# A change to a kernel

A Trainium2 kernel in Tile. Each change is traced through the code before it is run; then its result is given, and at the end why.

## The inputs

From the reference program:

~~~python
D_MODEL = 1024
BATCH = 1
SEQ = 1024
DEPTH = 1
DEC_BATCH = 8
DEC_SEQ = 1
PAST_LEN = 8192
PAGE_SIZE = 128
D_A = D_MODEL
CHUNK = 128
GW_A = 128
G_A = D_A // GW_A
D_B = D_MODEL
H_B = 16
BW_B = D_B // H_B
CONV_W = 4
C_RG = 8.0
EPS = 1e-6
SPLIT_SIZES = (D_A, D_A, D_A, D_B, D_B, D_MODEL, D_MODEL)
SPLIT_IDX = tuple(int(s) for s in np.cumsum(SPLIT_SIZES)[:-1])
D_IN = int(sum(SPLIT_SIZES))
kernel_name = "hybrid_gmlp_rglru_decoder_step"
_drawn_inputs = setup_inputs
def setup_inputs(seed: int = 0) -> dict:
    key = jax.random.key(seed)
    ks = jax.random.split(key, 24)
    f32 = jnp.float32
    n = lambda k, shape, s: jax.random.normal(k, shape, f32) * s
    a0 = jax.random.uniform(ks[19], (DEPTH, D_B), f32, 0.9, 0.999)
    p = a0 ** (1.0 / C_RG)
    lam = jnp.log(p) - jnp.log1p(-p)
    return {
        "x_prompt": n(ks[0], (BATCH, SEQ, D_MODEL), 1.0),
        "x_sample": n(ks[1], (DEC_BATCH, DEC_SEQ, D_MODEL), 1.0),
        "c_prompt": n(ks[2], (BATCH, D_MODEL), 1.0),
        "c_sample": n(ks[3], (DEC_BATCH, D_MODEL), 1.0),
        "state_rglru_h": n(ks[4], (DEPTH, DEC_BATCH, D_B), 0.5),
        "state_conv": n(ks[5], (DEPTH, DEC_BATCH, CONV_W - 1, D_B), 1.0),
        "w_ada": n(ks[6], (DEPTH, D_MODEL, 3 * D_MODEL), 0.5 * D_MODEL ** -0.5),
        "b_ada": n(ks[7], (DEPTH, 3 * D_MODEL), 0.01),
        "norm_g": 1.0 + n(ks[8], (DEPTH, D_MODEL), 0.05),
        "w_in": n(ks[9], (DEPTH, D_MODEL, D_IN), D_MODEL ** -0.5),
        "v_norm_g": 1.0 + n(ks[10], (DEPTH, D_A), 0.05),
        "w_s": n(ks[11], (DEPTH, G_A, CHUNK, CHUNK), CHUNK ** -0.5),
        "b_s": 1.0 + n(ks[12], (DEPTH, G_A, CHUNK), 0.1),
        "conv_w": n(ks[13], (DEPTH, CONV_W, D_B), CONV_W ** -0.5),
        "conv_b": n(ks[14], (DEPTH, D_B), 0.01),
        "w_rg_a": n(ks[15], (DEPTH, H_B, BW_B, BW_B), BW_B ** -0.5),
        "b_rg_a": n(ks[16], (DEPTH, D_B), 0.01),
        "w_rg_x": n(ks[17], (DEPTH, H_B, BW_B, BW_B), BW_B ** -0.5),
        "b_rg_x": n(ks[18], (DEPTH, D_B), 0.01),
        "lam": lam,
        "w_pa": n(ks[20], (DEPTH, D_A, D_MODEL), D_A ** -0.5),
        "w_pb": n(ks[21], (DEPTH, D_B, D_MODEL), D_B ** -0.5),
        "w_out": n(ks[22], (DEPTH, D_MODEL, D_MODEL), D_MODEL ** -0.5),
        "final_g": 1.0 + n(ks[23], (D_MODEL,), 0.05),
    }
def setup_inputs(seed=0):
    import zlib
    import numpy as np
    out = dict(_drawn_inputs(seed))
    spreads = {}
    factors = {'b_s': 4.782, 'b_rg_a': 31.678, 'b_rg_x': 8.0}
    for name, (base, spread) in spreads.items():
        noise = np.random.default_rng([zlib.crc32(name.encode()), seed]).standard_normal(out[name].shape)
        drawn = base * np.exp(spread * noise) if base else spread * noise
        out[name] = __import__('jax').numpy.asarray(drawn.astype(out[name].dtype))
    for name, factor in factors.items():
        out[name] = (out[name] * factor).astype(out[name].dtype)
    return out
~~~

## The kernel

This version passes the check below. Parts that the changes do not touch are left out, as marked.

~~~python
from contextlib import ExitStack
import concourse.bass as bass
import concourse.tile as tile
from concourse import mybir
from concourse.masks import make_identity
from concourse._compat import with_exitstack
F32 = mybir.dt.float32
F32R = mybir.dt.float32r
AF = mybir.ActivationFunctionType
ALU = mybir.AluOpType
P = 128
D = 1024
KT = D // P
NP = 1024
NS = 8
T = NP + NS
NT = NP // P
CH = T // 3
QW = T // 4
QP = NP // 4
HT = T // 2
HD = 512
NF = 2
EPS = 1e-6
C_RG = 8.0
NSLOT = 36
O_U, O_V, O_GA, O_XB, O_GB, O_ZA, O_ZB = (i * D for i in range(7))
V_SH, V_SC, V_NG, V_CB, V_BE, V_BO, V_LAM, V_CW, V_END = 0, 8, 16, 24, 32, 40, 48, 56, 88
class InOrder:
    def __init__(self, tc, eng, on):
        self.tc, self.eng, self.on = tc, eng, on
    def __getattr__(self, name):
        f = getattr(self.eng, name)
        def call(*args, **kwargs):
            ins = f(*args, **kwargs)
            if self.on[0]:
                self.last = self.tc.keep_in_program_order(ins).ins
            return ins
        return call
# ... lines 40 to 74 left out
):
    nc = tc.nc
    in_order = [False]
    V, A, TE = (InOrder(tc, e, in_order) for e in (nc.vector, nc.scalar, nc.tensor))
    G, S = (InOrder(tc, e, in_order) for e in (nc.gpsimd, nc.sync))
    const = ctx.enter_context(tc.tile_pool(name="const", bufs=1))
    slots = ctx.enter_context(tc.tile_pool(name="slots", bufs=NSLOT))
    sml = ctx.enter_context(tc.tile_pool(name="sml", bufs=2))
    psp = [None]
    drm = ctx.enter_context(tc.tile_pool(name="drm", bufs=1, space=bass.MemoryType.DRAM))
    win = w_in[0]
    wada = w_ada[0]
    def ctile(shape, name, dt=F32):
        return const.tile(shape, dt, tag=name, name=name)
    def slot(name, shape=None, dt=F32):
        t = slots.tile([P, T], dt, tag="s", name=name)
        if shape is None:
            return t[:, 0:T]
        n = 1
        for d in shape[1:]:
            n *= d
        v = t[:, 0:n]
        if len(shape) == 3:
            v = v.rearrange("p (a b) -> p a b", a=shape[1])
        elif len(shape) == 4:
            v = v.rearrange("p (a b c) -> p a b c", a=shape[1], b=shape[2])
        return v
    def bank(name):
        if pairs_of_banks[0]:
            return pair_bank(name)[:, 0, :]
        return psp[0].tile([P, HD], F32, tag="ps", name=name)
    def pair_bank(name):
        return psp[0].tile([P, 2, HD], F32, tag="pp", name=name)
# ... lines 108 to 110 left out
    aux, wst = [None], [None]
    def new_phase(bufs=8):
        phase.close()
        pairs_of_banks[0] = bufs == 4
        psp[0] = phase.enter_context(
            tc.tile_pool(
                name="psp", bufs=bufs, space=bass.MemoryType.PSUM, reuse_waits="tile"
            )
        )
        for pool, name in ((wst, "wst"), (aux, "aux")):
            pool[0] = phase.enter_context(tc.tile_pool(name=name, bufs=4, reuse_waits="tile"))
    new_phase()
    def half_tile(name):
        return aux[0].tile([P, HT], F32, tag="fk", name=name, bufs=5 if pairs_of_banks[0] else 3)
    def tok8(tt):
        return tt // 2 * QW + tt % 2 * P
    def tok(tt):
        return (tt % 4) // 2 * QW + tt % 2 * P
    def split(hi, lo, src, eng=None):
        A.activation(hi, src, AF.Copy)
        (eng or V).tensor_tensor(lo, src, hi.bitcast(F32), ALU.subtract)
    last_w = [None]
    def load_raw(name, shape, parts):
        raw = wst[0].tile(shape, F32, tag="raw", name=f"raw_{name}", bufs=4)
        for dst, src in parts(raw):
            last_w[0] = S.dma_start(out=dst, in_=src).ins
        return raw
    def load_split(name, shape, parts):
        raw = load_raw(name, shape, parts)
        hi = wst[0].tile(shape, F32R, tag="wf", name=f"hi_{name}", bufs=4)
        lo = wst[0].tile(shape, F32R, tag="wf", name=f"lo_{name}", bufs=4)
        split(hi[:], lo[:], raw[:])
        return hi, lo
    def load_w(name, w2d, col):
        return load_split(
            name,
            [P, KT, P],
            lambda r: [(r[:], w2d[:, col : col + P].rearrange("(k p) n -> p k n", p=P))],
        )
# ... lines 150 to 168 left out
    def warm(n):
        for _ in range(n):
            TE.matmul(wup[:, 0:P], ident, ident, start=True, stop=True)
    pre_act = ctile([P, 2], "pre_act")
    A.activation(pre_act, nhalf, AF.Silu)
    def inv_rms(name, ss, rows, n, rs=None):
        ms = sml.tile([P, 8], F32, tag="ms", name=f"ms_{name}", bufs=4)
        if rs is None:
            rs = sml.tile([P, 8], F32, tag="rs", name=f"rs_{name}", bufs=4)
        V.tensor_scalar(ms[:rows, :n], ss, 1.0 / D, EPS, ALU.mult, ALU.add)
        G.tensor_tensor(
            rs[:rows, :n], ms[:rows, :n], nhalf[:rows, 0:1].broadcast_to([rows, n]), ALU.pow
        )
        return rs[:rows, :n]
    crow = sml.tile([72, P], F32, tag="rows", name="crow", bufs=4)
    nc.sync.dma_start(out=crow[0:64, :], in_=c_sample.rearrange("b (k p) -> (b k) p", p=P))
    nc.sync.dma_start(out=crow[64:72, :], in_=c_prompt.rearrange("b (k p) -> (b k) p", p=P))
    def ada_parts(kt, half):
        rows = wada[half * HD : (half + 1) * HD]
        return lambda r: [
            (
                r[:, :, j * P : (j + 1) * P],
                rows[:, j * D + kt * P : j * D + (kt + 1) * P].rearrange("(k p) n -> p k n", p=P),
            )
            for j in range(2)
        ]
    def ada_raw(kt):
        out = []
        for q in range(2):
            if kt < 8:
                raw = slot(f"raw_ada{kt}_{q}", [P, 4, 2 * P])
            else:
                raw = wst[0].tile([P, 4, 2 * P], F32, tag="raw", name=f"raw_ada{kt}_{q}", bufs=4)
            for dst, src in ada_parts(kt, q)(raw):
                last_w[0] = nc.sync.dma_start(out=dst, in_=src).ins
            out.append(raw)
        return out
    adas = {}
    def ada_hi(kt, q):
        hi = wst[0].tile([P, 4, 2 * P], F32R, tag="wf", name=f"hi_ada{kt}_{q}", bufs=4)
        A.activation(hi[:], adar[kt][q][:], AF.Copy)
        adas[kt, q] = [hi]
    def ada_lo(kt, q):
        lo = wst[0].tile([P, 4, 2 * P], F32R, tag="wf", name=f"lo_ada{kt}_{q}", bufs=4)
        V.tensor_tensor(lo[:], adar[kt][q][:], adas[kt, q][0][:].bitcast(F32), ALU.subtract)
        adas[kt, q].append(lo)
    def ada_split(kt, q):
        ada_hi(kt, q)
        ada_lo(kt, q)
# ... lines 218 to 230 left out
    def x_src(tt):
        return x_prompt[0, tt * P : (tt + 1) * P, :] if tt < NT else x_sample[:, 0, :]
    xts = {}
    def x_load(tt):
        if tt in (6, 7):
            xt = aux[0].tile([P, D], F32, tag="x", name=f"x{tt}", bufs=2)
        else:
            xt = slot(f"x{tt}", [P, D])[0 : P if tt < NT else NS]
        xts[tt] = xt
        if tt in (6, 7):
            with tc.issue_after(last_w[0]):
                last_w[0] = nc.sync.dma_start(out=xt, in_=x_src(tt)).ins
        else:
            last_w[0] = nc.sync.dma_start(out=xt, in_=x_src(tt)).ins
    xrs = {}
    def x_sq(tt):
        rows = P if tt < NT else NS
        ss = xrs[tt] = sml.tile([P, 1], F32, tag="ssx", name=f"ssx{tt}", bufs=4)[:rows]
        A.activation(junk[:rows], xts[tt], AF.Square, accum_out=ss)
    def x_ms(tt):
        xrs[tt] = inv_rms(f"x{tt}", xrs[tt], P if tt < NT else NS, 1)
    def x_rms(tt):
        x_sq(tt)
        x_ms(tt)
    def x_scale(tt, eng):
        eng.tensor_scalar(xts[tt], xts[tt], xrs[tt], None, ALU.mult)
    vec = ctile([P, V_END], "vec")
    def vec_load(eng, parts):
        a = parts[0][0]
        e = parts[-1][0] + parts[-1][1].shape[0] // P
        vrow = sml.tile([e - a, P], F32, tag="rows", name=f"vrow{a}", bufs=4)
# ... lines 262 to 282 left out
    def vec_fin(vrow, a, e):
        ps = bank(f"vec{a}")
        TE.transpose(ps[:, 0 : e - a], vrow, ident[0 : e - a, 0 : e - a])
        A.activation(vec[:, a:e], ps[:, 0 : e - a], AF.Copy)
# ... lines 287 to 290 left out
    def wv_raw(kt):
        raw = wvr[kt] = wst[0].tile([P, 2, HD], F32, tag="raw", name=f"raw_wv{kt}", bufs=4)
        for half in range(2):
            c0 = O_V + half * HD
            last_w[0] = nc.sync.dma_start(
                out=raw[:, half], in_=win[kt * P : (kt + 1) * P, c0 : c0 + HD]
            ).ins
# ... lines 298 to 320 left out
    def ada_full(kt, q):
        if q == 0:
            adaps[kt] = bank(f"ada{kt}")
        for k in range(4):
            TE.matmul(
                adaps[kt][0:9, 0 : 2 * P],
                scf[:, 4 * q + k, 0:9],
                adar[kt][q][:, k, :],
                start=(q == 0 and k == 0),
                stop=(q == 1 and k == 3),
            )
    ats = {}
    def ada_at(kt):
        ps = adaps[kt]
        at = ats[kt] = sml.tile([9, 2, P], F32, tag="at", name=f"at{kt}", bufs=1)
        atv = at[:].rearrange("p j n -> p (j n)")
        if kt < NF:
            A.activation(atv, ps[0:9, 0 : 2 * P], AF.Copy)
        else:
            A.activation(atv, ps[32:41, 0 : 2 * P], AF.Copy)
            V.tensor_tensor(atv, ps[0:9, 0 : 2 * P], atv, ALU.add)
    def ada_ss(kt):
        ps, at = adaps[kt], ats[kt]
# ... lines 344 to 356 left out
    def make_ht(kt, t0, n):
        ps = bank(f"ht{kt}_{t0}")
        for j in range(n):
            TE.transpose(ps[:, j * P : (j + 1) * P], xts[t0 + j][:, kt * P : (kt + 1) * P], ident)
        return ps, kt, t0, n
    def h_tile(kt, half):
        if (kt, half) not in h:
            h[kt, half] = slots.tile([P, 2, HT], F32R, tag="s", name=f"h{kt}_{half}")
        return h[kt, half]
    def runs(t0, n):
        if n == 4 and t0 % 4 == 0:
            return [(0, n)]
        out, a = [], t0
        while a < t0 + n:
            b = min(t0 + n, a // 2 * 2 + 2)
            out.append((a - t0, b - a))
            a = b
        return out
    def put_h(ps, kt, t0, n, mid=None, *args):
        a8, s8 = av[:, kt, 8:9], sv[:, kt, 8:9]
        hf = sml.tile([P, HD], F32, tag="hf", name=f"hf{kt}_{t0}", bufs=1)[:, 0 : n * P]
# ... lines 378 to 397 left out
    def make_h(kt, t0, n):
        put_h(*make_ht(kt, t0, n))
# ... lines 400 to 426 left out
    def wv_hi(kt, half):
        t = slot(f"wv{kt}_{half}", [P, 2, HD], F32R)
        wv[kt, half] = (t[:, 0], t[:, 1])
        return t[:, 0], wvr[kt][:, half]
    def wv_lo(kt, half):
        hi, lo = wv[kt, half]
        V.tensor_tensor(lo, wvr[kt][:, half], hi.bitcast(F32), ALU.subtract)
    def wv_split(kt, half):
        A.activation(*wv_hi(kt, half), AF.Copy)
        wv_lo(kt, half)
    def tok_mm(ps, xhl, whl, k, rows, c0, sl, passes=(0, 1, 2)):
        xh, xl = xhl
        wh, wl = whl
        for j in passes:
            a, b = ((xh, wh), (xh, wl), (xl, wh))[j]
            TE.matmul(
                ps[0:rows, 0 : sl.stop - sl.start],
                a[:, c0 : c0 + rows],
                b[:, sl],
                start=(k == 0 and j == 0),
                stop=(k == KT - 1 and j == 2),
            )
    def packed_mm(ps, pk, whl, k, sl):
        for j, b in enumerate(whl):
            TE.matmul(
                ps[0:41, 0 : sl.stop - sl.start],
                pk[:, k, 0:41],
                b[:, sl],
                start=(k == 0 and j == 0),
                stop=(k == KT - 1 and j == 1),
            )
    def unpack(dst, ps, n):
        A.activation(dst, ps[32 : 32 + n, :], AF.Copy)
        V.tensor_tensor(dst, ps[0:n, :], dst, ALU.add)
    h0s = slice(0, HD)
    vps = {}
    def v_mm(kt, tts, half):
        for tt in tts:
            if (tt, half) not in vps:
                vps[tt, half] = bank(f"v{tt}_{half}")
        for j in range(3):
            for tt in tts:
                ht = h[kt, tt // 4]
                hx = (ht[:, 0], ht[:, 1])
                tok_mm(vps[tt, half], hx, wv[kt, half], kt, P, tok(tt), h0s, (j,))
# ... lines 472 to 580 left out
    vd = drm.tile([NP, D], F32, tag="vd", name="vd")
    def v_evac(tt, half, ps, late=False):
        st = half_tile(f"vst{tt}_{half}")[:, 0:HD]
        with tc.high_priority(offset=400 if late else 0):
            V.tensor_copy(st, ps)
            A.activation(junk[:, 0:HD], ps, AF.Square, accum_out=ssv[:, tt, half : half + 1])
        nc.sync.dma_start(out=vd[tt * P : (tt + 1) * P, half * HD : (half + 1) * HD], in_=st)
    vsr = slot("vsr", [P, D])[0:NS]
    def v_tile(tt, half):
        ps = bank(f"v{tt}_{half}")
        for k in range(KT):
            if tt < NT:
                ht = h[k, tt // 4]
                tok_mm(ps, (ht[:, 0], ht[:, 1]), wv[k, half], k, P, tok(tt), h0s)
            else:
                packed_mm(ps, hsp, wv[k, half], k, h0s)
        if tt < NT:
            v_evac(tt, half, ps, True)
        else:
            unpack(vsr[:, half * HD : (half + 1) * HD], ps, NS)
    def ht3(k0):
        ps = bank(f"ht3_{k0}")
        for j in range(4):
            c0 = (k0 + j) * P
            TE.transpose(ps[:, j * P : (j + 1) * P], xts[3][:, c0 : c0 + P], ident)
        for j in range(4):
            put_h(ps[:, j * P : (j + 1) * P], k0 + j, 3, 1)
# ... lines 608 to 640 left out
    def softplus():
# ... lines 642 to 656 left out
        V.tensor_scalar(crg, l3, C_RG, None, ALU.mult)
        V.tensor_scalar(ncrg, l3, -C_RG, None, ALU.mult)
    softplus()
    for tt in (6, 7):
# ... lines 661 to 664 left out
    def spatial_consts():
        ones1 = sml.tile([9, 2, P], F32, tag="at", name="ones1", bufs=1)[0:1, 0]
        G.memset(ones1, 1.0)
        vgr = sml.tile([KT, P], F32, tag="rows", name="vgr", bufs=4)
        w0r = sml.tile([1, KT], F32, tag="w0r", name="w0r", bufs=1)
# ... lines 670 to 689 left out
    HF = {}
    def x_forms(kp):
        a11, a21 = h[kp, 0], h[kp, 1]
        a12, a22 = h[kp + 4, 0], h[kp + 4, 1]
        f1 = slots.tile([P, 2, HT], F32, tag="s", name=f"f1_{kp}")
        f2 = slots.tile([P, 2, HT], F32, tag="s", name=f"f2_{kp}")
        f3 = slots.tile([P, 2, HT], F32, tag="s", name=f"f3_{kp}")
# ... lines 697 to 700 left out
        def form(name, src):
            t = slots.tile([P, 2, HT], F32R, tag="s", name=f"{name}_{kp}")
            split(t[:, 0], t[:, 1], src)
            HF[name, kp] = t
        V.tensor_tensor(f3[:, 0], f1[:, 1], f2[:, 1], ALU.add)
        form("S1", f3[:, 0])
        V.tensor_tensor(f3[:, 1], f3[:, 0], f1[:, 0], ALU.subtract)
        form("S2", f3[:, 1])
        HF["A11", kp], HF["A12", kp], HF["A22", kp] = a11, a12, a22
        def third():
            V.tensor_tensor(f1[:, 1], f1[:, 0], f1[:, 1], ALU.subtract)
            form("S3", f1[:, 1])
        def fourth():
            V.tensor_tensor(f2[:, 0], f2[:, 0], f3[:, 1], ALU.subtract)
            form("S4", f2[:, 0])
        return third, fourth
    ya, yb, mg = [], [], []
    sbs, xbs, scan_out = {}, {}, {}
    conv_out = {}
    def spill(tag):
        return [drm.tile([P, T], F32, tag=f"{tag}{m}", name=f"{tag}{m}") for m in range(KT)]
    yad, ybd, zad, zbd, mbd = (spill(n) for n in ("yad", "ybd", "zad", "zbd", "mbd"))
    NSPLIT = 4
    ybs = [
        drm.tile([P, 2, 2, HT], F32, tag=f"ybs{i}", name=f"ybs{i}") for i in range(NSPLIT)
    ]
    ofm = ctile([P, 20, KT], "ofm")
    def q4(t):
        return t[:, 0:T].rearrange("p (q x) -> p q x", q=4)
    FORMS = ("p1", "p6", "p5", "p2", "p7", "p3", "p4")
    XOF = {"p1": "A11", "p6": "S2", "p5": "S1", "p2": "A12", "p7": "S3", "p3": "S4", "p4": "A22"}
# ... lines 732 to 741 left out
    OPENERS = (units[0], ("B", 1))
    wr, wfs = {}, {}
    def load_unit(u):
        kind, m = u
        out = []
        if kind in "CB":
            w2d = w_pa[0] if u == ("C", 1) else w_pb[0]
            for j in range(2):
                raw = wst[0].tile([P, 2, HD], F32, tag="raw", name=f"raw_{kind}{m}_{j}", bufs=4)
# ... lines 751 to 759 left out
        for j, off in enumerate(pairs[kind]):
            raw = wst[0].tile([P, 2, HD], F32, tag="raw", name=f"raw_{kind}{m}_{j}", bufs=4)
# ... lines 762 to 768 left out
    def sums(u, f):
# ... lines 770 to 772 left out
        if f == ("p4" if first else "p6"):
            t = wst[0].tile([P, 2, HD], F32, tag="wt", name=f"wt_{u[0]}{u[1]}", bufs=1)
            wr[u].append(t)
            eng.tensor_tensor(t[:, 0], ry[:, 0], rx[:, 0], ALU.subtract)
            eng.tensor_tensor(t[:, 1], ry[:, 1], t[:, 0], ALU.subtract)
            if first:
                t4 = half_tile("wt4")[:, 0:HD]
                wr[u].append(t4)
                eng.tensor_tensor(t4, rx[:, 1], t[:, 1], ALU.subtract)
        elif f == "p7":
            eng.tensor_tensor(ry[:, 0], ry[:, 1], ry[:, 0], ALU.subtract)
        elif f == "p4":
            t = wr[u][2]
            eng.tensor_tensor(t[:, 1], rx[:, 1], t[:, 1], ALU.subtract)
    def prep(u, f):
        rx, ry = wr[u][0:2]
        src = {
            "p1": lambda: rx[:, 0],
            "p2": lambda: rx[:, 1],
            "p3": lambda: ry[:, 1],
            "p7": lambda: ry[:, 0],
            "p5": lambda: wr[u][2][:, 0],
            "p6": lambda: wr[u][2][:, 1],
            "p4": lambda: wr[u][3] if u in OPENERS else wr[u][2][:, 1],
        }[f]()
        w = wst[0].tile([P, 2, HD], F32R, tag="wf", name=f"wf_{u[0]}{u[1]}{f}", bufs=3)
        split(w[:, 0], w[:, 1], src)
        wfs[u, f] = w
    def seven(u, f, ps, start):
        w = wfs.pop((u, f))
        for c in range(2):
            sl = slice(c * QW, (c + 1) * QW)
            n = 0
            for kp in range(4):
                x = (YF if u[0] == "B" else HF)[XOF[f], kp]
                ks = slice(kp * P, (kp + 1) * P)
                for a, b in ((0, 0), (0, 1), (1, 0)):
# ... lines 810 to 818 left out
    def h2(t):
        return t.rearrange("p (c x) -> p c x", c=2)
    FIRST = ("p1", "p4", "p2", "p6", "p5", "p7", "p3")
    stages = [
        (u, f)
        for u in units
        for f in ((None,) * 8 if u[0] == "C" else FIRST if u in OPENERS else FORMS)
    ]
    later = []
    side = {}
    def ahead(n, step):
        if n < len(stages) and stages[n][1]:
            step(*stages[n])
    def unit(n0, u, use):
# ... lines 833 to 838 left out
        def copy_out(key, src):
            t[key] = half_tile(f"{key}_{name}")
            A.activation(h2(t[key][:]), src, AF.Copy)
        def evac(f):
            if f == "p1":
                copy_out("s1", va)
            elif f == "p6":
                V.tensor_tensor(vb, vb, h2(t["s1"][:]), ALU.add)
                copy_out("u2", vb)
            elif f == "p5":
                copy_out("p5", vc)
            elif f == "p2":
                use("x", 0, va)
            elif f == "p7":
                V.tensor_tensor(h2(use("y", 1, t["p5"])), vb, h2(t["p5"][:]), ALU.add)
            elif f == "p3":
                V.tensor_tensor(h2(use("y", 0, t["u2"])), vc, h2(t["u2"][:]), ALU.add)
            elif first:
                copy_out("p4", vd_)
            else:
                use("x", 1, vb)
            if first and f == "p7":
                V.tensor_tensor(vb, vb, h2(t["p4"][:]), ALU.add)
                use("x", 1, vb)
        for j, f in enumerate(FIRST if first else FORMS):
            bank_of = {"p1": pa_, "p2": pa_, "p6": pb_, "p7": pb_, "p4": pd_, "p5": pc_, "p3": pc_}
            now = later[:]
            later.clear()
            seven(u, f, bank_of[f], f in ("p1", "p6", "p5") or (first and f == "p4"))
            for step in now:
                step()
            later.append(lambda f=f: evac(f))
            if n0 + j > 0:
                ahead(n0 + j + 2, prep)
# ... lines 873 to 875 left out
    def classical(n0, u, w, ys, use):
        ps = [pair_bank(f"{u[0]}{u[1]}_{q}") for q in range(4)]
        for j in range(8):
# ... lines 879 to 882 left out
            for k in range(4 * part, 4 * part + 4):
                xh, xl = ys(k, q % 2)
                ks = slice(k // 2 * P, k // 2 * P + P)
                for c in range(2):
                    sl = slice(c * QW, (c + 1) * QW)
                    for i, (a, b) in enumerate(((hi, xh), (hi, xl), (lo, xh))):
                        TE.matmul(
                            ps[q][:, c, 0:QW],
# ... lines 891 to 897 left out
            if part:
                later.append(lambda q=q: use(q // 2, q % 2, ps[q][:, :, 0:QW]))
            ahead(n0 + j + 2, prep)
            ahead(n0 + j + 4, sums)
# ... lines 902 to 905 left out
    def use_g(m):
        def use(which, half, src):
            sl = slice(half * HT, (half + 1) * HT)
            if which == "x":
                d = h2(t3s[m][:, sl])
                V.tensor_tensor(d, src, d, ALU.mult)
            else:
                if half == 1:
                    t1s[m] = slot(f"t1_{m}")
                return t1s[m][:, sl]
        return use
    def silu(t):
        A.activation(t, t, AF.Silu)
    def z_store(out, half, d):
        S.dma_start(out=out[:, half * HT : (half + 1) * HT], in_=d[:])
    def z_late(m, step):
        if step == 0:
            z_x(m, 0, zxs.pop(m))
            return
        for half, d in zys[m][step - 1 : step]:
            A.activation(d[:], d[:], AF.Sigmoid)
            later.append(lambda half=half, d=d: z_store(zbd[m], half, d))
    def use_z(m):
        zys[m] = []
        def use(which, half, src):
            if which == "y":
                zys[m].append((half, src))
                return src[:]
            if half == 0:
                zxs[m] = src
            else:
                z_x(m, 1, src)
        return use
    def z_x(m, half, src):
        d = half_tile(f"za{m}_{half}")
        A.activation(h2(d[:]), src, AF.Sigmoid)
        later.append(lambda: z_store(zad[m], half, d))
    def use_r(i):
        def use(which, half, src):
# ... lines 945 to 959 left out
            else:
                if half == 1:
                    scan_out[i, "g"] = slot(f"gr{i}")
                return scan_out[i, "g"][:, half * HT : (half + 1) * HT]
        return use
    vn = {}
    def v_load(g):
        vg = slot(f"vg{g}", [P, NT, P])
        S.dma_start(
            out=vg,
            in_=vd[:, g * P : (g + 1) * P].rearrange("(n p) c -> p n c", p=P),
        )
        wsr = aux[0].tile([P, 3, P], F32, tag="c1", name=f"wsr{g}", bufs=2)
        S.dma_start(out=wsr[:, 0], in_=w_s[0, g])
        for j in (1, 2):
            S.dma_start(out=wsr[:, j], in_=b_s[0, g].partition_broadcast(P))
        vn[g] = {"v": vg, "w": wsr}
    def v_mask(g):
        wsr = vn[g]["w"]
        G.affine_select(
            out=wsr[:, 0],
            in_=wsr[:, 0],
            pattern=[[-1, P]],
            compare_op=ALU.is_ge,
            fill=0.0,
            base=0,
            channel_multiplier=1,
        )
    def v_scale(g):
        vg = vn[g]["v"]
        vf = vg
        V.tensor_tensor(
            vf,
            vf,
            rsv[:].rearrange("p (j o) -> p j o", o=1).broadcast_to([P, NT, P]),
            ALU.mult,
        )
    def v_hi(g):
        vnh = slot(f"vnh{g}", [P, NT, P], F32R)
        A.activation(vnh, vn[g]["v"], AF.Copy)
        vn[g]["h"] = vnh
    def v_lo(g):
        vg, vnh = vn[g]["v"], vn[g]["h"]
        vnl = vn[g]["l"] = slot(f"vnl{g}", [P, NT, P], F32R)
        V.tensor_tensor(vnl, vg, vnh.bitcast(F32), ALU.subtract)
    def v_wst(g):
        wsr = vn[g]["w"]
        ps = pair_bank(f"wst{g}")
        TE.transpose(ps[:, 0, 0:P], wsr[:, 0], ident)
        def fin():
            wsb = aux[0].tile([P, 2, P], F32R, tag="c2", name=f"wsb{g}", bufs=1)
            split(wsb[:, 0], wsb[:, 1], ps[:, 0, 0:P])
            vn[g]["b"] = wsb
        later.append(fin)
    def sp_mm(g, pr):
# ... lines 1015 to 1042 left out
        later.append(fin)
    def y_a(g):
        V.tensor_tensor(t3s[g][:], t3s[g][:], t1s[g][:], ALU.mult)
        later.append(lambda: S.dma_start(out=yad[g], in_=t3s[g]))
    def col(off, i):
        return vec[:, off + i : off + i + 1]
# ... lines 1049 to 1052 left out
    def load_rgconsts():
        strow = sml.tile([64, P], F32, tag="rows", name="strow", bufs=4)
        srow = [sml.tile([96, P], F32, tag="rows", name=f"srow{j}", bufs=4) for j in range(2)]
        scv = state_conv[0].rearrange("b w (k p) -> (b w k) p", p=P)
        with tc.issue_after(last_w[0]):
            nc.sync.dma_start(
                out=strow, in_=state_rglru_h[0].rearrange("b (k p) -> (b k) p", p=P)
            )
            for j in range(2):
                nc.sync.dma_start(out=srow[j], in_=scv[j * 96 : (j + 1) * 96, :])
            nc.sync.dma_start(out=conv_sample[0, :, 0:2, :], in_=state_conv[0, :, 1:3, :])
        rgrows.extend([strow, srow])
    def rg_transposes():
        strow, srow = rgrows
        pss = consts_pair[:, 1]
        TE.transpose(pss[:, 0:64], strow, ident[0:64, 0:64])
        for j in range(2):
            TE.transpose(pss[:, 64 + 96 * j : 160 + 96 * j], srow[j], ident[0:96, 0:96])
# ... lines 1071 to 1074 left out
        def taps(off):
            return (
                vec[:, off : off + KT].rearrange("p (k o) -> p k o", o=1).broadcast_to([P, KT, NS])
            )
# ... lines 1079 to 1085 left out
    def load_rg(i):
        t = rgw[i] = aux[0].tile([P, 4, 64], F32, tag="c1", name=f"rgw{i}", bufs=2)
        for wr_, order in ((w_rg_a, (0, 3)), (w_rg_x, (1, 2))):
            for hd, c in enumerate(order):
                for r in (0, 64):
                    S.dma_start(out=t[r : r + 64, c, :], in_=wr_[0, 2 * i + hd])
    def rg_split(i):
        bdt = aux[0].tile([P, 2, 2 * P], F32R, tag="c3", name=f"bdt{i}", bufs=1)
        split(bdt[:, 0], bdt[:, 1], rgw[i][:].rearrange("p c j -> p (c j)"))
        rgw[i] = [bdt[:, j].rearrange("p (g n) -> p g n", g=2) for j in range(2)]
    def conv(i, half, taps):
        if half == 0 and taps[0] == 0:
            conv_out[i] = [slot(f"xc{i}")]
        xx, xc = xbs[i], conv_out[i][0]
        c0 = half * HD
        d = xc[:, c0 : c0 + HD]
        for k in taps:
            x = xx[:, c0 + k : c0 + k + HD]
            if k == 0:
                A.activation(d, x, AF.Identity, bias=col(V_CB, i), scale=col(V_CW, i))
            else:
                V.scalar_tensor_tensor(d, x, col(V_CW + 8 * k, i), d, ALU.mult, ALU.add)
    def conv_s(i):
        xx, xc = xbs[i], conv_out[i][0]
        V.scalar_tensor_tensor(
            xc[:, NP:T], ofm[:, 12:20, i], col(V_CW + 24, i), pre[:, i, :], ALU.mult, ALU.add
        )
        V.tensor_copy(ofm[:, 1:4, i], xx[:, NP : NP + 3])
    def conv_split(i, hd):
        xc = conv_out[i][0]
        xt = slot(f"x{'eo'[hd]}{i}", dt=F32R)
        conv_out[i].append(xt)
        r, q = (slice(0, 64), slice(64, P))[:: 1 - 2 * hd]
        A.activation(xt[r], xc[r], AF.Copy)
        V.tensor_tensor(xt[q], xc[r], xt[r].bitcast(F32), ALU.subtract)
    gates = {}
    def gate(i, hd, c):
# ... lines 1123 to 1126 left out
        for b in range(2):
            c0 = (2 * c + b) * QW
            for j, wb in enumerate(rgw[i]):
                TE.matmul(
                    ps[:, b, 0:QW],
# ... lines 1132 to 1136 left out
        def fin():
            to = slice(64 * hd, 64 * hd + 64)
            for g in range(2):
                rows = slice(64 * (g ^ hd), 64 * (g ^ hd) + 64)
                A.activation(
                    h2(gates[i][g][to, c * HT : (c + 1) * HT]),
                    ps[rows, :, 0:QW],
                    AF.Sigmoid,
                    bias=vec[rows, (V_BE, V_BO)[hd] + i : (V_BE, V_BO)[hd] + i + 1],
                )
        later.append(fin)
    def chain(i, step):
        xc = conv_out[i][0]
        r, ig = gates[i]
        if step == "tanh":
            scan_out[i] = slot(f"th{i}")
            A.activation(scan_out[i], r, AF.Tanh, scale=crg[:, i : i + 1])
            return
        th = scan_out[i]
        if step == "in":
            V.tensor_tensor(ig[:], ig[:], xc[:], ALU.mult)
        elif step == "exp":
            A.activation(r, r, AF.Exp, scale=ncrg[:, i : i + 1])
        elif step == "sq":
            sq = scan_out[i, "sq"] = slot(f"sq{i}")
            A.activation(sq, r, AF.Square)
        elif step == "mul":
            sq = scan_out[i, "sq"]
            V.scalar_tensor_tensor(th[:], sq[:], 1.0, th[:], ALU.add, ALU.mult)
        elif step == "sqrt":
            A.activation(th, th, AF.Sqrt)
        elif step == "gin":
            V.tensor_tensor(ig[:], th[:], ig[:], ALU.mult)
        elif step == "scan":
            V.tensor_tensor_scan(th[:, 0:NP], r[:, 0:NP], ig[:, 0:NP], 0.0, ALU.mult, ALU.add)
        elif step == "end":
            V.tensor_tensor(th[:, NP:T], r[:, NP:T], h0v[:, i, :], ALU.mult)
            V.tensor_tensor(th[:, NP:T], th[:, NP:T], ig[:, NP:T], ALU.add)
            V.tensor_copy(ofm[:, 0:1, i], th[:, NP - 1 : NP])
            V.tensor_copy(ofm[:, 4:12, i], th[:, NP:T])
    def y_rnn(i):
        gr, th = scan_out[i, "g"], scan_out[i]
        g4 = q4(gr)
        V.tensor_tensor(
            g4[:, :, 0:QP], g4[:, :, 0:QP], th[:, 0:NP].rearrange("p (q x) -> p q x", q=4), ALU.mult
        )
        V.tensor_tensor(
            g4[:, :, QP:QW], g4[:, :, QP:QW], th[:, NP:T].rearrange("p (q x) -> p q x", q=4), ALU.mult
        )
        if i < KT - 1:
            later.append(lambda: S.dma_start(out=ybd[i], in_=gr))
    def y_hi(i):
        A.activation(scan_out[i][:].bitcast(F32R), scan_out[i, "g"], AF.Copy)
        S.dma_start(out=ybs[i][:, :, 0, :], in_=h2(scan_out[i][:]))
    def y_lo(i):
        gr = scan_out[i, "g"]
        V.tensor_tensor(scan_out[i][:], gr, scan_out[i], ALU.subtract)
        S.dma_start(out=ybs[i][:, :, 1, :], in_=h2(scan_out[i][:]))
    YA, YF, yraw, ysum = {}, {}, {}, {}
    def ya_tile(k, half):
        t = YA[k, half] = slots.tile([P, 2, HT], F32R, tag="s", name=f"yp{k}_{half}")
        if k % 2 == 0 and half == 0:
            YF["A11", k // 2] = t
        elif k % 2:
            YF[("A12", "A22")[half], k // 2] = t
        return t
    def yb_parts(k):
        for half in range(2):
            G.dma_start(out=ya_tile(k, half), in_=ybs[k][:, half])
    def yb_raw(k):
        yraw[k] = slot(f"ybr{k}")
        S.dma_start(out=yraw[k], in_=ybd[k])
    def yb_split(k):
        for half in range(2):
            t = ya_tile(k, half)
            split(t[:, 0], t[:, 1], yraw[k][:, half * HT : (half + 1) * HT])
    def y_sums(kp, step=None):
        x, y = yraw[2 * kp], yraw[2 * kp + 1]
        x0, x1, y0, y1 = x[:, 0:HT], x[:, HT:T], y[:, 0:HT], y[:, HT:T]
        todo = (
            (y1, x1, y1, ALU.add),
            (x1, x0, x1, ALU.subtract),
            (x0, y1, x0, ALU.subtract),
            (y0, y0, x0, ALU.subtract),
        )
        for args in todo if step is None else todo[step : step + 1]:
            V.tensor_tensor(*args)
    ysd = [[drm.tile([P, T], F32, tag=f"ysd{p}{j}", name=f"ysd{p}{j}") for j in range(2)] for p in range(3)]
    def y_early(kp, step):
        if step == 0:
            yb_raw(2 * kp)
            yraw[2 * kp + 1] = scan_out[2 * kp + 1, "g"]
        elif step < 5:
            y_sums(kp, step - 1)
        else:
            for j in range(2):
                S.dma_start(out=ysd[kp][j], in_=yraw.pop(2 * kp + j))
    def y_late(kp):
        for j in range(2):
            t = ysum[2 * kp + j] = slot(f"ysr{2 * kp + j}")
            S.dma_start(out=t, in_=ysd[kp][j])
    def y_form(kp, name):
        x, y = ysum[2 * kp], ysum[2 * kp + 1]
        src = {"S1": y[:, HT:T], "S2": x[:, 0:HT], "S3": x[:, HT:T], "S4": y[:, 0:HT]}[name]
        t = YF[name, kp] = slots.tile([P, 2, HT], F32R, tag="s", name=f"y{name}_{kp}")
        split(t[:, 0], t[:, 1], src)
    sbt = {}
    def sb_load(m, halves_):
        if halves_:
            for half in range(2):
                t = sbt[m, half] = half_tile(f"sb{m}_{half}")[:]
                S.dma_start(out=t, in_=zbd[m][:, half * HT : (half + 1) * HT])
            return
        t = slot(f"sb{m}")
        S.dma_start(out=t, in_=zbd[m])
        for half in range(2):
            sbt[m, half] = t[:, half * HT : (half + 1) * HT]
    def pb_put(m, half, src):
        d = sbt[m, half]
        V.tensor_tensor(h2(d), src, h2(d), ALU.mult)
        later.append(lambda: S.dma_start(out=mbd[m][:, half * HT : (half + 1) * HT], in_=d))
    def use_b(u):
        def use(which, half, src):
            if which == "x":
                pb_put(2 * u, half, src)
                return None
            later.append(lambda: pb_put(2 * u + 1, half, h2(src[:])))
            return src[:]
        return use
    def do_states(_, w):
        pso = [bank(f"pso{j}") for j in range(2)]
        orow = [sml.tile([96, P], F32, tag="rows", name=f"orow{j}", bufs=4) for j in range(2)]
        ofv = ofm[:].rearrange("p q k -> p (q k)")
        for j, (a, n) in enumerate(((0, 96), (96, 64))):
            TE.transpose(pso[j][0:n, 0:P], ofv[:, a : a + n], ident)
            A.activation(orow[j][0:n, :], pso[j][0:n, 0:P], AF.Copy)
# ... lines 1273 to 1285 left out
    def do_gate(k, w):
        if k == 0:
            pg.extend((bank("pg0"), bank("pg1")))
        for j, wj in enumerate(w):
            for half in range(2):
                TE.matmul(
# ... lines 1292 to 1297 left out
        if k == KT - 1:
            gsm = gts["s"] = slot("gsm", [P, D])[0:9]
            gbc = gts["p"] = slot("gbc", [P, D])
            grow = drm.tile([1, D], F32, tag="grow", name="grow")
# ... lines 1302 to 1308 left out
    def y_load(name, src, out, k):
        yr = slot(f"{name}r{k}")
        S.dma_start(out=yr, in_=src[k])
        out.append(yr)
    def y_split(name, out, k):
        yh, yl = slot(f"{name}h{k}", dt=F32R), slot(f"{name}l{k}", dt=F32R)
        split(yh, yl, out[k])
        out[k] = (yh, yl)
    pat = {}
    def pa_load(m):
        sa, mb = slot(f"sa{m}"), slot(f"mb{m}")
        S.dma_start(out=sa, in_=zad[m])
        S.dma_start(out=mb, in_=mbd[m])
        pat[m] = sa, mb
        mg.append((slot(f"mgh{m}", dt=F32R), slot(f"mgl{m}", dt=F32R)))
# ... lines 1324 to 1353 left out
    wsrc = {"pa": (w_pa[0], 0)}
    todo = list(ops)
    loaded = []
    ready = {}
    def fetch_load():
        if not todo:
            return
        kind, i = todo.pop(0)
        if kind == "gate":
            raw = load_raw(
                f"gate{i}", [P, D], lambda r: [(r[:], wada[i * P : (i + 1) * P, 2 * D : 3 * D])]
            )
        else:
            w2d, off = wsrc[kind]
            raw = load_raw(
                f"{kind}{i}",
                [P, KT, P],
                lambda r: [
                    (r[:], w2d[:, i * P : (i + 1) * P].rearrange("(k p) n -> p k n", p=P))
                ],
            )
        loaded.append((kind, i, raw))
    def fetch_split():
        if not loaded:
            return
        kind, i, raw = loaded.pop(0)
        if kind == "gate":
            hi, lo = (slot(f"gw{i}_{j}", [P, D], F32R) for j in range(2))
        elif i == 2:
            hi, lo = (slot(f"pa{i}_{j}", [P, KT, P], F32R) for j in range(2))
        else:
            hi, lo = (
                wst[0].tile([P, KT, P], F32R, tag="wf", name=f"{kind}{i}_{j}", bufs=4) for j in range(2)
# ... lines 1387 to 1390 left out
    new_phase(bufs=4)
    load_unit(units[0])
    for kp in range(3):
        for step in x_forms(kp):
# ... lines 1395 to 1399 left out
    v_tile(3, 1)
    for t, step in enumerate(x_forms(3)):
        side.setdefault(1 + t, []).append(step)
    consts_pair = pair_bank("consts")
    spatial_consts()
    do_rgconsts()
    ssv1 = ctile([P, NT], "ssv1")
    V.tensor_tensor(ssv1, ssv[:, :, 0], ssv[:, :, 1], ALU.add)
    rsv = ctile([P, NT], "rsv")
    inv_rms("v", ssv1[:], P, NT, rsv)
    G.tensor_tensor(vgb, vsr, vgb, ALU.mult)
    nc.sync.dma_start(out=chunk_v_sample[0, :, 0, :], in_=vgb)
    load_rg(0)
    def do(f, *args):
        return lambda: f(*args)
    def at(t, f, *args):
        side.setdefault(t, []).append(do(f, *args))
    def silu_of(tiles, k):
        silu(tiles[k] if tiles is t1s else tiles[k, "g"])
    EARLY = (27, 28, 29, 30, 31)
    def recurrent(i):
        n = pos["R", i]
        at(n + 5, conv, i, 0, (0, 1))
        at(n + 6, conv, i, 0, (2, 3))
        at(n + 6, rg_split, i)
        at(n + 7, conv, i, 1, (0, 1, 2))
        at(n + 8, conv, i, 1, (3,))
        at(n + 8, conv_s, i)
        at(n + 8, conv_split, i, 0)
        at(n + 10, gate, i, 0, 0)
        at(n + 9, conv_split, i, 1)
        at(n + 11, gate, i, 0, 1)
        at(n + 12, gate, i, 1, 0)
        at(n + 13, gate, i, 1, 1)
        last = i + 1 == KT
        at(n + 15 + 4 * last, silu_of, scan_out, i)
        if i > 0:
            at(n + 15 + 4 * last, silu_of, t1s, i - 1)
            if not last:
                at(n + 17, y_a, i - 1)
        steps = ("tanh", "in", "exp", "sq", "mul", "sqrt", "gin", "scan", "end")
        last = i + 1 == KT
        when = (14, 15, 15, 16, 17, 17, 18, 19, 20) if last else (14, 15, 16, 17, 18, 18, 19, 20, 22)
        for t, step in zip(when, steps):
            at(n + t, chain, i, step)
        at(n + 23 - 2 * last, y_rnn, i)
        if i < NSPLIT:
            at(n + 24, y_hi, i)
            at(n + 25, y_lo, i)
        if i in (1, 3, 5):
            at(n + 24, y_early, i // 2, 0)
            for step, t in enumerate(EARLY):
                at(n + t, y_early, i // 2, 1 + step)
        if i + 1 < KT:
            at(n + 9, load_rg, i + 1)
    def spatial(g, n):
        at(n - 9, v_load, g)
        at(n - 7, v_mask, g)
        at(n - 7, v_wst, g)
        at(n - 7, v_scale, g)
        at(n - 6, v_hi, g)
        at(n - 5, v_lo, g)
        at(n - 3, sp_mm, g, 0)
        at(n - 2, sp_mm, g, 1)
    for i in range(KT):
        recurrent(i)
        spatial(i, pos["G", i] + 5 * (i + 1 == KT))
        for step in range(3):
            at(pos["Z", i] + 5 + step, z_late, i, step)
    cw = {}
    def w_split(u, j):
        hi, lo = (slot(f"w{u[0]}{u[1]}_{j}_{p}", [P, 2, HD], F32R) for p in range(2))
        split(hi, lo, wr[u][j][:])
        cw.setdefault(u, []).append((hi, lo))
    c = pos["C", 0]
    for k in range(NSPLIT):
        at(c - 6 + k // 2, yb_parts, k)
    at(c - 4, yb_raw, 4)
    at(c - 4, yb_raw, 5)
    at(c - 3, yb_raw, 6)
    at(c - 3, w_split, ("C", 0), 0)
    at(c - 2, w_split, ("C", 0), 1)
    at(c - 1, yb_split, 4)
    at(c, yb_split, 5)
    at(c, yraw.__setitem__, 7, None)
    side[c][-1] = lambda: yraw.__setitem__(7, scan_out[KT - 1, "g"])
    at(c + 1, yb_split, 6)
    at(c + 2, yb_split, 7)
    at(c, y_a, KT - 2)
    at(c + 1, silu_of, t1s, KT - 1)
    at(c + 3, y_a, KT - 1)
    at(c - 1, y_late, 0)
    at(c, y_late, 1)
    at(c + 2, y_late, 2)
    at(c + 9, y_sums, 3)
    at(c + 9, lambda: ysum.update({k: yraw[k] for k in (6, 7)}))
    for kp, t in ((0, 2), (1, 4), (2, 6), (3, 9)):
        for name, t in (("S2", t), ("S1", t + 1), ("S3", t + 1 + kp % 2), ("S4", t + 2)):
            at(c + t, y_form, kp, name)
    for m in range(2):
        at(c + 2, sb_load, m, True)
    for m in range(2, KT):
        at(pos["B", m // 2] + 0, sb_load, m, False)
    d = pos["C", 1]
    for k, (a, b) in enumerate(
        ((-9, -7), (-8, -6), (-6, -4), (-5, -3), (-4, -2), (-3, -1), (-2, 0), (-1, 1))
    ):
        at(d + a, y_load, "ya", yad, ya, k)
        at(d + b, y_split, "ya", ya, k)
    at(d - 2, w_split, ("C", 1), 0)
    at(d - 1, w_split, ("C", 1), 1)
    for m in range(2):
        at(d + 2, pa_load, m)
    at(d + 2, fetch_load)
    at(d + 5, fetch_split)
    users = {"R": use_r, "Z": use_z, "G": use_g, "B": use_b}
    for n, u in enumerate(units):
        if n == 0:
            in_order[0] = True
        if n + 1 < len(units):
            load_unit(units[n + 1])
        if u == ("C", 0):
            classical(
                pos[u],
                u,
                cw[u],
                lambda k, half: (YA[k, half][:, 0], YA[k, half][:, 1]),
                lambda j, half, src: pb_put(j, half, src),
            )
        elif u == ("C", 1):
            classical(
                pos[u],
                u,
                cw[u],
                lambda k, half: [y[:, half * HT : (half + 1) * HT] for y in ya[k]],
                lambda j, half, src: pa_put(j, half, src),
            )
        else:
            unit(pos[u], u, users[u[0]](u[1]))
    for step in later:
# ... lines 1540 to 1544 left out
    def wo_load(k):
        raw = load_raw(f"wo{k}", [P, D], lambda r: [(r[:], w_out[0][k * P : (k + 1) * P, :])])
        hi, lo = slot(f"woh{k}", [P, D], F32R), slot(f"wol{k}", [P, D], F32R)
        split(hi[:], lo[:], raw[:])
        wo[k] = (hi, lo)
    acts = {"pa": do_pa, "gate": do_gate}
    for kind, i in ops:
# ... lines 1552 to 1554 left out
        if (kind, i) == ("pa", 3):
            do_states(0, None)
        if (kind, i) == ("pa", KT - 1):
            for k in range(2):
                wo_load(k)
        acts[kind](i, ready.pop((kind, i), None))
    gbc, gsm = gts["p"], gts["s"]
    for k in range(2, KT):
# ... lines 1563 to 1566 left out
    def y_dst(tt):
        return y_prompt[0, tt * P : (tt + 1) * P, :] if tt < NT else y_sample[:, 0, :]
    def halves(step):
        return [slice(c, c + step) for c in range(0, D, step)]
    xr, ssq = {}, {}
    def residual(tt, ps, sl, n):
        rows = P if tt < NT else NS
        if tt not in xr:
            xr[tt] = aux[0].tile([P, D], F32, tag="xr", name=f"xr{tt}", bufs=3)[0:rows]
            with tc.issue_after(last_w[0]):
                nc.sync.dma_start(out=xr[tt], in_=x_src(tt))
            ssq[tt] = sml.tile([P, 4], F32, tag="sso", name=f"sso{tt}", bufs=4)
# ... lines 1579 to 1590 left out
        if n == 0:
            V.tensor_scalar(ss[:, 3:4], ss[:, 0:1], D * EPS, None, ALU.add)
        if sl.stop < D:
            if n > 0:
                V.tensor_tensor(ss[:, 3:4], ss[:, 3:4], ss[:, n : n + 1], ALU.add)
        else:
            ms = sml.tile([P, 1], F32, tag="ms", name=f"ms_o{tt}", bufs=4)[0:rows]
            rs = sml.tile([P, 1], F32, tag="rs", name=f"rs_o{tt}", bufs=4)[0:rows]
# ... lines 1599 to 1602 left out
    def finish(tt):
        rs = ssq[tt]
        c = 640
        V.tensor_scalar(xr[tt][:, 0:c], xr[tt][:, 0:c], rs, None, ALU.mult)
        A.activation(xr[tt][:, c:D], xr[tt][:, c:D], AF.Copy, scale=rs)
        for sl in (slice(0, c), slice(c, D)) if tt < NT else (slice(0, D),):
            nc.sync.dma_start(out=y_dst(tt)[:, sl], in_=xr[tt][:, sl])
# ... lines 1610 to 1635 left out
_INS = [
# ... lines 1637 to 1640 left out
_OUTS = [
# ... lines 1642 to 1644 left out
def kernel(**inputs):
# ... lines 1646 to 1648 left out
    nc = bacc.Bacc("TRN2", target_bir_lowering=False, num_devices=1)
    arrays, args = {}, []
    for name in _INS:
        a = np.ascontiguousarray(inputs[name])
        arrays[f"in_{name}_dram"] = a
        args.append(
            nc.dram_tensor(
# ... lines 1656 to 1658 left out
    for i, shape in enumerate(_OUTS):
        args.append(nc.dram_tensor(f"out_{i}_dram", shape, F32, kind="ExternalOutput").ap())
    with tile.TileContext(nc) as tc:
        tile_hybrid_step(tc, *args)
    r = run_bass_kernel_spmd(nc, [arrays], core_ids=[0])
    return tuple(r.results[0][f"out_{i}_dram"] for i in range(len(_OUTS)))
~~~

## The check

Each version is built for the chip and then run in the instruction-level simulator with its race detector on. The run must end, and the outputs must be finite and agree with the reference within bounds. A version can fail by a data race, a semaphore race, a deadlock, NaN or inf, wrong values, a read of memory that it has not written, or a refusal by the build. The simulator fills memory that was never written with NaN and refuses most reads of bytes that still belong to an earlier tile. Tile gives a tile its slot at its first write; tiles of one tag take their slots in the order in which the code first writes them, while other ready work may be reordered; a deadlock over slots is found when the kernel is built.

## Change 1, to the kernel above

~~~diff
--- before.py
+++ after.py
@@ -1192,7 +1192,7 @@
         gr = scan_out[i, "g"]
         V.tensor_tensor(scan_out[i][:], gr, scan_out[i], ALU.subtract)
         S.dma_start(out=ybs[i][:, :, 1, :], in_=h2(scan_out[i][:]))
-    YA, YF, yraw, ysum = {}, {}, {}, {}
+    YA, YF, yraw = {}, {}, {}
     def ya_tile(k, half):
         t = YA[k, half] = slots.tile([P, 2, HT], F32R, tag="s", name=f"yp{k}_{half}")
         if k % 2 == 0 and half == 0:
@@ -1210,33 +1210,15 @@
         for half in range(2):
             t = ya_tile(k, half)
             split(t[:, 0], t[:, 1], yraw[k][:, half * HT : (half + 1) * HT])
-    def y_sums(kp, step=None):
+    def y_sums(kp):
         x, y = yraw[2 * kp], yraw[2 * kp + 1]
         x0, x1, y0, y1 = x[:, 0:HT], x[:, HT:T], y[:, 0:HT], y[:, HT:T]
-        todo = (
-            (y1, x1, y1, ALU.add),
-            (x1, x0, x1, ALU.subtract),
-            (x0, y1, x0, ALU.subtract),
-            (y0, y0, x0, ALU.subtract),
-        )
-        for args in todo if step is None else todo[step : step + 1]:
-            V.tensor_tensor(*args)
-    ysd = [[drm.tile([P, T], F32, tag=f"ysd{p}{j}", name=f"ysd{p}{j}") for j in range(2)] for p in range(3)]
-    def y_early(kp, step):
-        if step == 0:
-            yb_raw(2 * kp)
-            yraw[2 * kp + 1] = scan_out[2 * kp + 1, "g"]
-        elif step < 5:
-            y_sums(kp, step - 1)
-        else:
-            for j in range(2):
-                S.dma_start(out=ysd[kp][j], in_=yraw.pop(2 * kp + j))
-    def y_late(kp):
-        for j in range(2):
-            t = ysum[2 * kp + j] = slot(f"ysr{2 * kp + j}")
-            S.dma_start(out=t, in_=ysd[kp][j])
+        V.tensor_tensor(y1, x1, y1, ALU.add)
+        V.tensor_tensor(x1, x0, x1, ALU.subtract)
+        V.tensor_tensor(x0, y1, x0, ALU.subtract)
+        V.tensor_tensor(y0, y0, x0, ALU.subtract)
     def y_form(kp, name):
-        x, y = ysum[2 * kp], ysum[2 * kp + 1]
+        x, y = yraw[2 * kp], yraw[2 * kp + 1]
         src = {"S1": y[:, HT:T], "S2": x[:, 0:HT], "S3": x[:, HT:T], "S4": y[:, 0:HT]}[name]
         t = YF[name, kp] = slots.tile([P, 2, HT], F32R, tag="s", name=f"y{name}_{kp}")
         split(t[:, 0], t[:, 1], src)
@@ -1416,7 +1398,6 @@
         side.setdefault(t, []).append(do(f, *args))
     def silu_of(tiles, k):
         silu(tiles[k] if tiles is t1s else tiles[k, "g"])
-    EARLY = (27, 28, 29, 30, 31)
     def recurrent(i):
         n = pos["R", i]
         at(n + 5, conv, i, 0, (0, 1))
@@ -1446,10 +1427,6 @@
         if i < NSPLIT:
             at(n + 24, y_hi, i)
             at(n + 25, y_lo, i)
-        if i in (1, 3, 5):
-            at(n + 24, y_early, i // 2, 0)
-            for step, t in enumerate(EARLY):
-                at(n + t, y_early, i // 2, 1 + step)
         if i + 1 < KT:
             at(n + 9, load_rg, i + 1)
     def spatial(g, n):
@@ -1487,15 +1464,29 @@
     at(c + 2, yb_split, 7)
     at(c, y_a, KT - 2)
     at(c + 1, silu_of, t1s, KT - 1)
-    at(c + 3, y_a, KT - 1)
-    at(c - 1, y_late, 0)
-    at(c, y_late, 1)
-    at(c + 2, y_late, 2)
-    at(c + 9, y_sums, 3)
-    at(c + 9, lambda: ysum.update({k: yraw[k] for k in (6, 7)}))
-    for kp, t in ((0, 2), (1, 4), (2, 6), (3, 9)):
-        for name, t in (("S2", t), ("S1", t + 1), ("S3", t + 1 + kp % 2), ("S4", t + 2)):
-            at(c + t, y_form, kp, name)
+    at(c + 13, y_a, KT - 1)
+    at(c - 1, yb_raw, 0)
+    at(c - 1, yb_raw, 1)
+    at(c, yb_raw, 2)
+    at(c, yb_raw, 3)
+    plan = {
+        2: (("sum", 0),),
+        3: (("S2", 0), ("sum", 1)),
+        4: (("S2", 1),),
+        6: (("sum", 2),),
+        7: (("S2", 2),),
+        8: (("sum", 3), ("S2", 3)),
+        9: (("S1", 0), ("S1", 1)),
+        10: (("S1", 2), ("S1", 3)),
+        11: (("S3", 0), ("S3", 1), ("S3", 2), ("S3", 3)),
+        12: (("S4", 0), ("S4", 1), ("S4", 2), ("S4", 3)),
+    }
+    for t, steps in plan.items():
+        for name, kp in steps:
+            if name == "sum":
+                at(c + t, y_sums, kp)
+            else:
+                at(c + t, y_form, kp, name)
     for m in range(2):
         at(c + 2, sb_load, m, True)
     for m in range(2, KT):
~~~

### Trace

1. The diff, hunk by hunk.
 - `YA, YF, yraw, ysum` loses `ysum`.
 - `y_sums(kp)` loses its step argument and always issues the four VectorE operations on `yraw[2*kp]` and `yraw[2*kp+1]`.
 - The `ysd` DRAM tiles, `y_early` and `y_late` go.
 - `y_form` reads `yraw` instead of `ysum`.
 - `EARLY` and its three scheduling lines in `recurrent` go.
 - `y_a(KT-1)` moves from c+3 to c+13. `yb_raw` of 0 and 1 comes at c-1, of 2 and 3 at c. A `plan` table sets the sums and forms from c+2 to c+12.
 - The only on-chip tag touched is `"s"` (36 slots). No PSUM bank, no explicit semaphore and no new shape is involved.

2. Does a removed name keep a reader? In the printed lines `ysum` was read by `y_form`, written by `y_late` and by the update lambda; all are edited or gone. `ysd` and `EARLY` had only the removed users. The printed text leaves no dangling name.

3. Who writes the bytes that `yb_raw(0..3)` reads? `y_rnn` ends with `if i < KT - 1: later.append(lambda: S.dma_start(out=ybd[i], in_=gr))`, so `ybd[0]` to `ybd[3]` are stored in full, [P, T], many units before c. The old `y_early` already loaded `ybd[0]`, `ybd[2]` and `ybd[4]`. The odd ones, 1 and 3, are new reads; their stores exist under the same condition. The Trainium skill, in its DMA page, says one queue does not order a load after a store; only the completion semaphore does. `ybd` is a pool tile, so the dependency is tracked and Tile emits the wait.

4. Could `ybd[1]` hold altered data? In `y_hi` and `y_lo` the writes go to `scan_out[i]`, while `gr` is only read. The old in-place sums over `gr` for i = 1, 3, 5 are gone, so `gr` holds the plain product at its store. Both halves of each `ybd` tile have the layout that `yb_split` already assumes.

5. Who writes `yraw[4..7]`, and is it read before the sums spoil it? Raws 4 and 5 load at c-4, 6 at c-3. `yb_split` of 4, 5, 6, 7 runs at c-1, c, c+1, c+2. Sum 2 is at c+6 and sum 3 at c+8, both later. The old code used a separate `ysum[4]` and `ysum[5]`; now the sums overwrite the raws in place, but only after the splits, and tile tracking carries the WAR waits across engines.
 - `yraw[7]` is set at c by the replaced `side[c][-1]`. That replacement still follows its `at(c, ...)` directly, and the new `at(c, yb_raw, 2)` comes after, so the index −1 still names the right entry.
 - Assuming three seven-step units before C0, `y_rnn(7)` lands at pos R7 + 21 = c, and `recurrent` registered it earlier than the replaced entry.

6. Are the sums the same arithmetic? The four lines are y1 = x1+y1, x1 = x0−x1 (operands `x1, x0, x1`), x0 = y1−x0 and y0 = y0−x0, in the old order. The argument order is (out, in0, in1), so each matches its tuple. Every form comes after its sum: S2(0) at c+3 after the sum at c+2; S2(1) at c+4 after c+3; S2(2) at c+7 after c+6; S2(3) at c+8 follows the sum in the same tuple. S1, S3 and S4 only read. Operands are SBUF F32 on VectorE, with F32R outputs from `split`; nothing new for the engine.

7. Is each form written before a product wants it? C0 takes stages c to c+7. With ("B",1) next and in `OPENERS`, it uses `FIRST`: p1 at c+8, p4 c+9, p2 c+10, p6 c+11, p5 c+12, p7 c+13, p3 c+14. By `XOF` these need S2 at c+11 (last formed c+8), S1 at c+12 (c+10), S3 at c+13 (c+11) and S4 at c+14 (c+12). The unit list is left out, but the names `units[0], ("B", 1)` agree. Even if products precede side steps within one stage, each form is ready a stage earlier.

8. Slots before C0. During the R, Z, G units `HF` holds 7×4 = 28 slots. G7 uses `FORMS`, releasing four per stage from c-7 to c-1.
 - Claims by c-6: 4 (`yb_parts` 0,1); c-5: 8; c-4: 10; c-3: 13 with `w_split`; c-2: 15; c-1: 19 with `YA[4]` and raws 0,1; c: 23.
 - Releases by the same stages: 8, 12, 16, 20, 24, 28, 28.
 - The new loads at c-1 and c take the very counts that `ysr0..3` took, so this stretch is unchanged.

9. Slots from c+2, the question being whether long-lived raws and a late `y_a(7)` pass 36 and deadlock, since the engines are held in program order.
 - At c+2: `YA` 16, raws 8, C0 weights 4, `t1s[7]` and (if it is a slot) `t3s[7]` 2: 30. S2(0) and S2(1) bring 32 at most.
 - At c+8: C0's weights are done, and `YA` of even k with half 1 are not in `YF`, so 12 stay. 12 + 8 + 2 + 4 S2 + 2 from `sb_load(2)` and `sb_load(3)` = 28.
 - c+9, c+10: eight less four, the four S1 forms: 32.
 - c+11: each S3 takes one (33) and is the last reader of an even raw, returning one: S3(0) 33 then 32, S3(3) the same.
 - c+12: each S4 takes one and ends an odd raw: peak 33 again.
 - c+13: `y_a(7)` and its deferred store free two. At c+15, 28 forms plus at most four `sb` slots make 32.

10. The phrase "eight less four" in step 9 is a slip: 28 plus four S1 forms is 32. No peak changes, and 33 is below 36. Earlier R, Z, G slots outside this list, such as `th7`, have their printed last reads by c+1; `chain` and others are partly left out, but they lie earlier and were not lengthened.

11. Does late `y_a(7)` starve a reader? `silu_of(t1s, 7)` is at c+1, before c+13. The store of `yad[7]` follows one stage on, and `y_load` of index 7 is at d-1. With three B units of seven stages d = c+29, so the load is at c+28. c+13 lies inside B1, so the side step is executed.

12. Removed waits: `y_early` and `y_late` carried only their own slot and DRAM dependencies. Their loss frees slots and S-queue issues in the R units; no other printed instruction relied on them.

13. Forecast. No step found a fault that is met on any schedule. The riskiest change is the eight raws living until S3 and S4 beside a held `t1s[7]`/`t3s[7]`; it peaks at 33 of `NSLOT = 36`, closed by `y_form` reading `yraw` for the last time as each S3 and S4 is taken. The in-place sums on raws 4 to 7 are closed by `yb_split` at c-1 to c+2. The version should pass.

Verdict before the run: it passes the check (chance of passing: 88 in 100).

### Result

The version passed the check.

## Why change 1 passed

A near version deadlocked:

~~~text
DeadlockException: Deadlock detected!
Tile th2_3677 (needed by I-3678, InstActivation from kernel.py::35) is waiting for a slot of tag 's' of pool 'slots' (bufs=36); all of that tag's slots are held by S1_0_1421, S1_1_1444, S1_2_1467, S1_3_1533, S2_0_1425, S2_1_1448, S2_2_1471, S2_3_1537, S3_0_1429, S3_1_1452, S3_2_1475, S3_3_1651, S4_0_1433, S4_1_1456, S4_2_1479, S4_3_1684, gr1_2542, gr2_3317, h0_0_177, h1_0_242, h2_0_346, h3_0_411, h4_0_493, h4_1_913, h5_0_578, h5_1_935, h6_0_663, h6_1_978, h7_0_734, h7_1_1000, ig2_3521, r2_3520, t1_1_3589, t3_1_3319, xc2_3335, ybr0_3596.
[cut]
~~~

From that version to this one (the hunks that bear on the fault; one other is left out):

~~~diff
--- before.py
+++ after.py
@@ -1211,31 +1211,13 @@
             t = ya_tile(k, half)
             split(t[:, 0], t[:, 1], yraw[k][:, half * HT : (half + 1) * HT])
-    def y_sums(kp, step=None):
+    def y_sums(kp):
         x, y = yraw[2 * kp], yraw[2 * kp + 1]
         x0, x1, y0, y1 = x[:, 0:HT], x[:, HT:T], y[:, 0:HT], y[:, HT:T]
-        todo = (
-            (y1, x1, y1, ALU.add),
-            (x1, x0, x1, ALU.subtract),
-            (x0, y1, x0, ALU.subtract),
-            (y0, y0, x0, ALU.subtract),
-        )
-        for args in todo if step is None else todo[step : step + 1]:
-            V.tensor_tensor(*args)
-    ysd = [[drm.tile([P, T], F32, tag=f"ysd{p}{j}", name=f"ysd{p}{j}") for j in range(2)] for p in range(3)]
-    def y_early(kp, step):
-        if step == 0:
-            yb_raw(2 * kp)
-            yraw[2 * kp + 1] = scan_out[2 * kp + 1, "g"]
-        elif step < 5:
-            y_sums(kp, step - 1)
-        else:
-            for j in range(2):
-                S.dma_start(out=ysd[kp][j], in_=yraw.pop(2 * kp + j))
-    def y_late(kp):
-        for j in range(2):
-            t = ysum[2 * kp + j] = slot(f"ysr{2 * kp + j}")
-            S.dma_start(out=t, in_=ysd[kp][j])
+        V.tensor_tensor(y1, x1, y1, ALU.add)
+        V.tensor_tensor(x1, x0, x1, ALU.subtract)
+        V.tensor_tensor(x0, y1, x0, ALU.subtract)
+        V.tensor_tensor(y0, y0, x0, ALU.subtract)
     def y_form(kp, name):
-        x, y = ysum[2 * kp], ysum[2 * kp + 1]
+        x, y = yraw[2 * kp], yraw[2 * kp + 1]
         src = {"S1": y[:, HT:T], "S2": x[:, 0:HT], "S3": x[:, HT:T], "S4": y[:, 0:HT]}[name]
         t = YF[name, kp] = slots.tile([P, 2, HT], F32R, tag="s", name=f"y{name}_{kp}")
@@ -1417,5 +1399,4 @@
     def silu_of(tiles, k):
         silu(tiles[k] if tiles is t1s else tiles[k, "g"])
-    EARLY = (35, 36, 37, 38, 39)
     def recurrent(i):
         n = pos["R", i]
@@ -1447,8 +1428,4 @@
             at(n + 24, y_hi, i)
             at(n + 25, y_lo, i)
-        if i in (1, 3, 5):
-            at(n + 33, y_early, i // 2, 0)
-            for step, t in enumerate(EARLY):
-                at(n + t, y_early, i // 2, 1 + step)
         if i + 1 < KT:
             at(n + 9, load_rg, i + 1)
@@ -1488,13 +1465,27 @@
     at(c, y_a, KT - 2)
     at(c + 1, silu_of, t1s, KT - 1)
-    at(c + 3, y_a, KT - 1)
-    at(c - 1, y_late, 0)
-    at(c, y_late, 1)
-    at(c + 2, y_late, 2)
-    at(c + 9, y_sums, 3)
-    at(c + 9, lambda: ysum.update({k: yraw[k] for k in (6, 7)}))
-    for kp, t in ((0, 2), (1, 4), (2, 6), (3, 9)):
-        for name, t in (("S2", t), ("S1", t + 1), ("S3", t + 1 + kp % 2), ("S4", t + 2)):
-            at(c + t, y_form, kp, name)
+    at(c + 13, y_a, KT - 1)
+    at(c - 1, yb_raw, 0)
+    at(c - 1, yb_raw, 1)
+    at(c, yb_raw, 2)
+    at(c, yb_raw, 3)
+    plan = {
+        2: (("sum", 0),),
+        3: (("S2", 0), ("sum", 1)),
+        4: (("S2", 1),),
+        6: (("sum", 2),),
+        7: (("S2", 2),),
+        8: (("sum", 3), ("S2", 3)),
+        9: (("S1", 0), ("S1", 1)),
+        10: (("S1", 2), ("S1", 3)),
+        11: (("S3", 0), ("S3", 1), ("S3", 2), ("S3", 3)),
+        12: (("S4", 0), ("S4", 1), ("S4", 2), ("S4", 3)),
+    }
+    for t, steps in plan.items():
+        for name, kp in steps:
+            if name == "sum":
+                at(c + t, y_sums, kp)
+            else:
+                at(c + t, y_form, kp, name)
     for m in range(2):
         at(c + 2, sb_load, m, True)
~~~

The tightest claim is the `"s"` tag, with `NSLOT = 36` and 28 slots held through the R, Z and G units by the forms. In the near version `at(n + 33, y_early, i // 2, 0)` with `EARLY = (35, 36, 37, 38, 39)` loads `ybr0` while the next recurrence grows, and keeps `gr1` for the in-place sums until the store at n+39. With three seven-step units per index, R2 is R1+21, so `tanh` of index 2 at R2+14 falls at R1+35, four steps before that store.

The message lists 28 forms plus `gr1`, `gr2`, `ig2`, `r2`, `t1_1`, `t3_1`, `xc2`, `ybr0`: exactly 36, and `th2` has none. The later releases (the n+39 store, `y_a` at R2+17) likely stand behind it in program order.

This version removes `y_early`, so `gr1` ends its use with `y_lo` at n+25, one step after its `ybd` store, and no raw is loaded there. Raws 0 to 3 come by `at(c - 1, yb_raw, 0)` and its three fellows, as G7 gives back its forms. The kernel before the change was protected by starting at n+24 and storing at n+31, which is R2+10, before `th2`. The deciding rule, 36 slots per tag, comes from the code; the holders come from the message.

The trace in hindsight. The forecast was right. Step 9 decided it, with steps 8 and 12. Step 1 is false at "its three scheduling lines": the hunk removes four, an `if`, an `at`, a `for` and an `at`. Step 9's "eight less four" was mended in step 10; the recount stands: 28 at c+8, 32 after c+10, 33 at c+11 and c+12.

The near message confirms step 8's 28 forms and settles step 9's "if it is a slot", since `t3_1` is listed. Step 12 noted freed slots in the R units without counting that crest, where the near version broke. Step 10 is false at "`chain` and others are partly left out" as far as `chain` goes: it is printed whole. Steps 5, 7 and 11 assumed the left-out unit list; the message fits three units per index among the R, Z and G units and says nothing of the B and C units. Step 9's release of C0's weights rests on left-out lines of `classical`. The pass settles the build's slot doubt; the chip was not run.

To carry over. When a change moves prefetches or in-place work among program-ordered steps that share one slot tag, count the tag's live tiles at every new first write, in the steps the work leaves as well as those it enters. Include the tiles kept alive only by a later store.
